# A change to a kernel

A Trainium2 kernel in raw Bass. Each change is traced through the code before it is run; then its result is given, and at the end why.

## The inputs

From the reference program:

~~~python
D_MODEL = 1024
BATCH = 1
SEQ = 256
DEPTH = 2
MEM_LEN = 256
XA_HEADS = 4
XA_HEAD_DIM = D_MODEL // XA_HEADS
D_FF = 256 * ((8 * D_MODEL // 3 + 255) // 256)
BRANCH_W = D_MODEL // 2
S5_GROUP = 16
S5_GROUPS = BRANCH_W // S5_GROUP
S5_STATE = 64
LRU_HEADS = 8
LRU_HEAD_DIM = BRANCH_W // LRU_HEADS
LRU_CONV = 4
LRU_C = 8.0
RW_HEAD_DIM = 64
RW_HEADS = BRANCH_W // RW_HEAD_DIM
RW_DECAY_RANK = 64
RW_A_RANK = 64
RW_GATE_RANK = 128
RW_COLS = 3 * BRANCH_W + RW_DECAY_RANK + RW_A_RANK + RW_GATE_RANK
N_BRANCH = 3
IN_COLS = BRANCH_W + 2 * BRANCH_W + RW_COLS + N_BRANCH * D_MODEL
IN_SPLITS = [BRANCH_W, 2 * BRANCH_W, 3 * BRANCH_W, 3 * BRANCH_W + RW_COLS]
RW_SPLITS = [BRANCH_W, 2 * BRANCH_W, 3 * BRANCH_W, 3 * BRANCH_W + RW_DECAY_RANK,
             3 * BRANCH_W + RW_DECAY_RANK + RW_A_RANK]
ALPHA = (2 * DEPTH) ** 0.25
BETA = (8 * DEPTH) ** -0.25
LN_EPS = 1e-5
RW_GN_EPS = 64e-5
kernel_name = "hybrid_s5_rglru_rwkv7_deepnorm_trunk"
~~~

The reference program's inputs, by name, type and shape:

~~~text
x: float32 [1, 256, 1024]
mem: float32 [1, 256, 1024]
ffn1_wg: float32 [2, 1024, 2816]
ffn1_wu: float32 [2, 1024, 2816]
ffn1_wd: float32 [2, 2816, 1024]
ln1_g: float32 [2, 1024]
ln1_b: float32 [2, 1024]
w_in: float32 [2, 1024, 6400]
s5_lam_re: float32 [2, 32, 64]
s5_lam_im: float32 [2, 32, 64]
s5_log_dt: float32 [2, 32]
s5_b_re: float32 [2, 32, 64, 16]
s5_b_im: float32 [2, 32, 64, 16]
s5_c_re: float32 [2, 32, 16, 64]
s5_c_im: float32 [2, 32, 16, 64]
s5_d: float32 [2, 512]
s5_glu_w1: float32 [2, 512, 1024]
s5_glu_w2: float32 [2, 512, 1024]
lru_conv_w: float32 [2, 4, 512]
lru_conv_b: float32 [2, 512]
lru_wa: float32 [2, 8, 64, 64]
lru_ba: float32 [2, 512]
lru_wx: float32 [2, 8, 64, 64]
lru_bx: float32 [2, 512]
lru_lambda: float32 [2, 512]
lru_w_out: float32 [2, 512, 1024]
rw_mu: float32 [2, 1792]
rw_w0: float32 [2, 512]
rw_w_up: float32 [2, 64, 512]
rw_a0: float32 [2, 512]
rw_a_up: float32 [2, 64, 512]
rw_g_up: float32 [2, 128, 512]
rw_k_k: float32 [2, 512]
rw_k_a: float32 [2, 512]
rw_r_k: float32 [2, 8, 64]
rw_ln_g: float32 [2, 512]
rw_ln_b: float32 [2, 512]
rw_w_out: float32 [2, 512, 1024]
mix_w_out: float32 [2, 1024, 1024]
ln2_g: float32 [2, 1024]
ln2_b: float32 [2, 1024]
xa_wq: float32 [2, 1024, 1024]
xa_wkv: float32 [2, 1024, 2048]
xa_wo: float32 [2, 1024, 1024]
ln3_g: float32 [2, 1024]
ln3_b: float32 [2, 1024]
ffn2_wg: float32 [2, 1024, 2816]
ffn2_wu: float32 [2, 1024, 2816]
ffn2_wd: float32 [2, 2816, 1024]
ln4_g: float32 [2, 1024]
ln4_b: float32 [2, 1024]
~~~

## The kernel

This version passes the check below. Parts that the changes do not touch are left out, as marked.

~~~python
from contextlib import ExitStack
import concourse.bass as bass
import numpy as np
from concourse import mybir
ALU = mybir.AluOpType
ACT = mybir.ActivationFunctionType
AX = mybir.AxisListType
F32 = mybir.dt.float32
F32R = mybir.dt.float32r
P = 128
D = 1024
T = 256
# ... lines 13 to 15 left out
W = 512
NF = F // P
ND = D // P
NW = W // P
NT = T // P
# ... lines 21 to 27 left out
RWT = 14
# ... lines 29 to 32 left out
RAW = 6
SPLIT = 3
PIECE = 1024
# ... lines 36 to 51 left out
    at, where = start, {}
# ... lines 53 to 93 left out
def plan():
    zs = [("z", j) for j in (0, 1, 6, 7, 8, 9, 10, 11, 12, 2, 3, 4, 5)]
    mid = [("gate", j) for j in range(4)] + [("w1", 0), ("w2", 0), ("w1", 1), ("w2", 1)]
    mid += [("gate", j) for j in range(4, 8)] + [("lru", 0), ("lru", 1)] + [("gate", j) for j in range(8, 12)]
    mid += [("memT", 0)] + [("k", j) for j in range(4)] + [("v", 0), ("rw", 0), ("rw", 1), ("v", 1)]
# ... lines 99 to 102 left out
BANKS_OF = {"rowsT": 1, "memT": 4, "cT": 2, "bT": 4, "k0": 1, "s5o": 1, "g0": 1, "u0": 1, "g1": 1, "u1": 1, "z": 1, "gate": 1, "w1": 2, "w2": 2,
            "lru": 2, "rw": 2, "k": 1, "v": 1, "q": 1, "attn": 1}
NOT_WEIGHTS = ("attn", "rowsT", "cT", "bT", "k0", "s5o", "memT")
PLAN = plan()
# ... lines 107 to 121 stand in the diff
ZORD = [x[1] for x in PLAN if x[0] == "z"]
def trunk(nc, io, consts, out):
    with ExitStack() as ctx:
        cursor = [(nc.sbuf_base + 63) // 32 * 32]
        def sb(name, n, dtype=F32):
            t = nc.alloc_sbuf_tensor_at(name, [P, n], dtype, offset=cursor[0])
            cursor[0] += 4 * n
            return t, cursor[0] - 4 * n
        def rounded(name, place, at, *dims):
            n = 1
            for d in dims:
                n *= d
            return view(nc.alloc_sbuf_tensor_at(name, [P, n], F32R, offset=place + 4 * at), 0, *dims)
        per_layer, layer = {}, [0]
        def sem(name, n=None):
            s = nc.alloc_semaphore(name)
            per_layer[s.name] = n
            return s
        def at(s, n):
            return s, layer[0] * per_layer[s.name] + n
        raw, raw_at = sb("ring_raw", RAW * PIECE)
        ring_lo = nc.alloc_sbuf_tensor_at("ring_lo", [P, RAW * PIECE], F32R, offset=raw_at)
        ring_hi, _ = sb("ring_hi", SPLIT * PIECE, F32R)
        xtok_t, _ = sb("x_tok", NT * D)
        xTh_t, _ = sb("xT_hi", ND * T, F32R)
# ... lines 147 to 153 stand in the diff
        small, _ = sb("small", 512)
        wgate, _ = sb("lru_gate_weights", 2 * NW * P)
        ups, _ = sb("up_weights", 2 * W)
        bT, _ = sb("s5_b", 2 * NW * P)
        cT, _ = sb("s5_c", 2 * NW * P)
        def view(region, at, *dims):
            n = 1
            for d in dims:
                n *= d
            v = region[:, at:at + n]
            if len(dims) == 1:
                return v
            names = "abcd"[:len(dims)]
            return v.rearrange(f"p ({' '.join(names)}) -> p {' '.join(names)}",
                               **{x: d for x, d in zip(names[1:], dims[1:])})
# ... lines 169 to 180 left out
        xT = [view(xTh_t, 0, ND, T), view(xTl_t, 0, ND, T)]
        hT = [rounded("hT_hi", a_at, 0, 2 * HELD, T), rounded("hT_lo", w_at, 6144, 2 * HELD, T)]
# ... lines 183 to 187 left out
        oT = [rounded("oT_hi", a_at, 4096, ND, T), rounded("oT_lo", w_at, 8192, ND, T)]
# ... lines 189 to 197 left out
        memT = [rounded("memT_hi", r_at, 0, ND, M), rounded("memT_lo", r_at, 2048, ND, M)]
        kmT = view(reg_r, 4096, ND, M)
        vm = view(reg_r, 6144, 2, D)
        zu = view(reg_z, 0, NW, T)
# ... lines 202 to 211 stand in the diff
        c_bd = [view(reg_z, 2048 + 512 * i, NW, P) for i in range(2)]
        rot = [view(reg_z, 3072 + 1024 * i, NS // 2, H) for i in range(3)]
        prow = view(reg_z, 6144, 2, P)
        W_ = view(reg_z, 1024, NQ, C)
        Y_ = view(reg_z, 2048, 2, NQ // 2, C)
        V_ = view(reg_z, 3072, 2, NQ // 2, C)
        yT = view(reg_z, 1024, NW, T)
# ... lines 219 to 221 left out
        wk = [view(work, 4096 + 1024 * i, NW, T) for i in range(4)]
# ... lines 223 to 239 left out
        merged_r = [rounded("merged_hi", w_at, 5120, ND, T), rounded("merged_lo", w_at, 7168, ND, T)]
# ... lines 241 to 271 left out
        upper = ctx.enter_context(nc.psum_tensor("banks4to7", [P, 2048], F32))
# ... lines 273 to 279 left out
        def rota(kind, j, b=0):
# ... lines 281 to 291 left out
        s_w = [sem(f"weights_loaded{i}") for i in range(RAW)]
# ... lines 293 to 333 left out
        s_fwd = sem("s5_rotated", 8)
        s_back = sem("s5_rotated_back", 8)
# ... lines 336 to 341 stand in the diff
        s_lth = sem("lru_tanh", 4)
        s_lq = sem("lru_square", 1)
        s_lm = sem("lru_multiplier", 1)
        s_yl = sem("lru_y", 4)
# ... lines 346 to 361 left out
        s_ops = sem("rwkv_operands", 1)
# ... lines 363 to 367 left out
        s_N = sem("rwkv_N", 5)
        s_Nb = sem("rwkv_N_masked", 6)
# ... lines 370 to 393 left out
        s_yrw = sem("rwkv_gated", 1)
# ... lines 395 to 414 left out
        def released(item, b):
            kind, j = item
            if kind in ("g0", "u0"):
                return s_h, j + 1
            if kind in ("g1", "u1"):
# ... lines 420 to 436 left out
            if kind == "w2":
                return s_glu, 2 * j + b + 1
            if kind == "w1":
                return s_m, 2 * j + b + 1
            if kind == "lru":
                return s_m, 4 + 2 * j + b + 1
            if kind == "rw":
# ... lines 444 to 453 left out
        def source(l, kind, j, m):
# ... lines 455 to 461 stand in the diff
                w = {"d0": "ffn1_wd", "d1": "ffn2_wd", "mix": "mix_w_out", "wo": "xa_wo"}[kind]
# ... lines 463 to 465 left out
            w, c0 = {"g0": ("ffn1_wg", 0), "u0": ("ffn1_wu", 0), "g1": ("ffn2_wg", 0), "u1": ("ffn2_wu", 0),
# ... lines 467 to 469 left out
        def slot(ring, i, nk, cols):
            return ring[:, i * PIECE:i * PIECE + nk * cols].rearrange("p (k n) -> p k n", k=nk)
        def number(kind, j, m, l=None):
            return (layer[0] if l is None else l) * len(PIECES) + INDEX[(kind, j, m)]
        def loaded(eng, n):
            eng.wait_ge(s_w[n % RAW], 16 * (n // RAW + 1))
        def raw_flat(n):
            return raw[:, (n % RAW) * PIECE:(n % RAW + 1) * PIECE]
        def lo_flat(n):
            return ring_lo[:, (n % RAW) * PIECE:(n % RAW + 1) * PIECE]
        def hi_flat(f):
            return ring_hi[:, (f % SPLIT) * PIECE:(f % SPLIT + 1) * PIECE]
        def split_index(kind, j, m=1, ahead=0, l=None, further=True):
            i = min(SPLIT_AT[number(kind, j, m, l)] + ahead, len(SPLITS) - 1)
            if further and i + 1 < len(SPLITS) and SPLITS[i + 1] == SPLITS[i] + 1:
# ... lines 485 to 493 left out
            def mark(self, ins, s):
                ins.then_inc(s, 1)
                self.n[s.name] = self.n.get(s.name, 0) + 1
                return self.n[s.name]
            def then(self, ins, s=None):
                s = s or self.chain
                self.eng.wait_ge(s, self.mark(ins, s))
        block = ctx.enter_context(nc.Block())
        @block.sync
        def _(sp):
# ... lines 504 to 543 left out
            def piece(l, n):
                kind, j, m = PIECES[n]
                n += l * len(PIECES)
                if n >= RAW:
                    sp.wait_ge(s_piece, n - RAW + 1)
                src, nk, cols = source(l, kind, j, m)
                sp.dma_start(slot(raw, n % RAW, nk, cols), src).then_inc(s_w[n % RAW], 16)
            for l in range(L):
                params = parameters(l)
                if l == 0:
                    for n in range(RAW):
# ... lines 555 to 558 left out
                    for n in range(RAW, len(PIECES)):
                        piece(0, n)
                        for dst, src, s in params[4 * (n - RAW):4 * (n - RAW + 1)]:
                            sp.dma_start(dst, src).then_inc(s, 16)
                else:
                    for n in range(len(PIECES)):
                        piece(l, n)
                        for dst, src, s in params[4 * n:4 * n + 4]:
                            sp.dma_start(dst, src).then_inc(s, 16)
# ... lines 568 to 572 left out
        def _(pe):
            mm = nc.tensor.matmul
            def claim(kind, j, b=0):
                r = ROTA_AT[((kind, j), b)]
                if r >= 4:
                    pe.wait_ge(*at(*released(*ROTA[r - 4])))
                elif layer[0]:
                    s, v = released(*max((x for x in ROTA if ROTA_AT[x] % 4 == r), key=ROTA_AT.get))
                    pe.wait_ge(*at(s, v - per_layer[s.name]))
                return banks[r % 4]
            def take(kind, j, m):
                n = number(kind, j, m)
                who, i = LO_AT[n]
                pe.wait_ge(s_lo[who], i + 1)
                _, nk, cols = source(0, kind, j, m)
                return [slot(ring_hi, SPLIT_AT[n] % SPLIT, nk, cols), slot(ring_lo, n % RAW, nk, cols)]
            def mm3(o, a, b, first, last, **kw):
                mm(o, a[0], b[0], start=first, stop=False, **kw)
# ... lines 591 to 604 stand in the diff
                    o = banks[rota(kind, j)]
                    w = take(kind, j, m)
                    for i, k in enumerate(range(ND) if kind == "k" else (4, 5, 0, 1, 6, 7, 2, 3)):
                        if ready is not None and i % 2 == 0:
                            ready(k // 2)
                        last = mm3(o[:, m * T:(m + 1) * T], [x[:, k, :] for x in w], [x[:, k, :] for x in src],
                                   i == 0, i == ND - 1)
                last.then_inc(s_piece, 1)
            def first_chunk(kind, j, n):
                o, order = claim(kind, j), (4, 5, 6, 7, 0, 1, 2, 3)
                ws = []
                for m in range(2):
                    ws.append(take(kind, j, m))
                    for i, k in enumerate(order):
# ... lines 619 to 625 left out
                        for w in ws[m]:
                            mm(o[:, m * T:(m + 1) * T], w[:, k, :], xT[0][:, k, :], start=(m == 0 and i == 0 and w is ws[0][0]),
                               stop=False, skip_group_check=True)
                for m in range(2):
                    for i, k in enumerate(order):
# ... lines 631 to 637 left out
                        last = mm(o[:, m * T:(m + 1) * T], ws[m][0][:, k, :], xT[1][:, k, :], start=False,
                                  stop=(i == ND - 1), skip_group_check=True)
                    last.then_inc(s_piece, 1)
            def by_channel(kind, j, src, ready=None):
                half_chunk(kind, j, 0, src, ready)
                half_chunk(kind, j, 1, src)
            def token_piece(kind, j, m, src, first):
                w = take(kind, j, m)
                for t in range(NT):
                    for h in range(2):
                        last = mm3(banks[4 + 2 * t + h][:, :], [x[:, held(kind, j) + m, t * P:(t + 1) * P] for x in src],
# ... lines 649 to 707 left out
            def turn_bc(kind, bs):
                for b in bs:
                    o, src = claim(kind, 0, b), (c_bd if kind == "cT" else b_bd)[b]
# ... lines 711 to 732 left out
            for l in range(L):
# ... lines 734 to 794 left out
                while zq:
                    if len(zq) == 1:
                        pe.wait_ge(*at(s_fwd, 8))
                        pe.wait_ge(*at(s_lora_in, 2))
                        for t in range(NW):
                            last = mm(bank(4 + t // 2, 2, T)[:, t % 2, :], ups[0:C, t * P:(t + 1) * P],
                                      lora_in[0:C, 0, :], start=True, stop=True)
                        last.then_inc(s_lora, 1)
                        for t in range(NW):
                            last = mm(bank(6 + t // 2, 2, T)[:, t % 2, :], ups[C:P, t * P:(t + 1) * P],
# ... lines 805 to 808 left out
                def gate(j):
                    by_channel("gate", j, xT)
# ... lines 811 to 813 left out
                for i in range(NW * NT):
                    last = mm(banks[4][:, 2 * i:2 * i + 2], kk_sq[:, i // NT, i % NT * P:i % NT * P + P],
                              const("half_state"), start=True, stop=True)
                last.then_inc(s_ss, 1)
                half_chunk("gate", 1, 0, xT)
                for t in range(NW):
                    last = mm(bank(6 + t // 2, 2, T)[:, t % 2, :], ups[:, W + t * P:W + (t + 1) * P],
                              lora_in[:, 1, :], start=True, stop=True)
                last.then_inc(s_lora, 1)
                half_chunk("gate", 1, 1, xT)
                pe.wait_ge(*at(s_nrr, 1))
                for i in range(NW * NT):
                    t, b = i // NT, i % NT
                    for h in range(2):
                        last = mm(bank(4 + t // 2, 2, T)[C * h:C * h + C, t % 2, b * P:b * P + P],
# ... lines 829 to 833 left out
                for h in range(2):
                    last = mm(banks[6 + h][:, :], const("heads"), rk[:, 2 * h:2 * h + 2, :], start=True, stop=True)
                last.then_inc(s_bon, 1)
                gate(3)
                pe.wait_ge(*at(s_ops, 1))
                pe.wait_ge(*at(s_bonr, 1))
                for q in range(NQ):
# ... lines 841 to 848 stand in the diff
                    t, c = q // NC, q % NC
                    a = V_AT + t * (T + 1) + 1 + C * c - C
# ... lines 851 to 857 stand in the diff
                for g in range(2):
                    for t in range(NW):
# ... lines 860 to 871 stand in the diff
                        q = 4 * g + i
                        for par in range(2):
                            r = slice(C * par, C * par + C)
                            last = mm(banks[4 + 2 * (g % 2) + par][:, i * P:(i + 1) * P], BK[r, q // NC, q % NC, :, :],
                                      AR[r, q // NC, q % NC, :, :], start=True, stop=True)
                    last.then_inc(s_G, 1)
                def turned_product(par, q, o):
                    r = slice(C * par, C * par + C)
                    return mm(o, BK[r, q // NC, q % NC, 0, :], AR[r, q // NC, q % NC, 0, :], start=True, stop=True)
                pe.wait_ge(*at(s_Ge, 6))
                for q in range(0, NQ, 2):
# ... lines 883 to 889 stand in the diff
                    for par in range(2):
                        last = turned_product(par, q, banks[6 - 2 * par + q // 8][C * par:C * par + C,
# ... lines 892 to 898 stand in the diff
                        r = slice(C * par, C * par + C)
                        last = mm(banks[6 - 2 * par + q // 8][r, (q % 8) * C:(q % 8 + 1) * C],
                                  AR[r, q // NC, q % NC, 0, :], BK[r, q // NC, q % NC, 0, :], start=True, stop=True)
# ... lines 902 to 908 stand in the diff
                        for par, qp in ORDER:
                            r, q = slice(C * par, C * par + C), 2 * k + qp
                            last = mm(banks[4 + par][C * qp:C * qp + C, k * C:k * C + C], M_[r, q, :], W_[r, q, :],
# ... lines 912 to 914 left out
                def solve_W():
                    for k in range(NQ // 2):
                        for par, qp in ORDER:
                            r = slice(C * qp, C * qp + C)
                            last = mm(banks[6 + qp][C * par:C * par + C, k * C:k * C + C], V_[r, par, k, :],
# ... lines 920 to 922 left out
                def solve_V(par):
                    for k in range(NQ // 2):
                        for qp in range(2):
                            r = slice(C * qp, C * qp + C)
                            last = mm(banks[4 + 2 * par + qp][r, k * C:k * C + C], Y_[r, par, k, :], V_[r, par, k, :],
# ... lines 928 to 930 left out
                def solve_last():
                    for k in range(NQ // 2):
                        for par, qp in ORDER:
                            r = slice(C * qp, C * qp + C)
                            last = mm(banks[6 + qp][C * par:C * par + C, k * C:k * C + C], Y_[r, par, k, :],
                                      V_[r, par, k, :], start=True, stop=True)
                            if k == NQ // 2 - 1 and (par, qp) in ORDER[2:]:
# ... lines 938 to 944 stand in the diff
                    else:
                        pe.wait_ge(*at(s_Va, 2 * i - 1))
                        pe.wait_ge(*at(s_Vd, 2 * i - 1))
                    solve_Y()
                    kind, j, src = fill[i]
                    half_chunk(kind, j, 0, src)
# ... lines 951 to 956 left out
                    if i == 4:
                        solve_last()
                        half_chunk(kind, j, 1, src)
                    else:
                        solve_W()
                        solve_V(0)
                        half_chunk(kind, j, 1, src)
# ... lines 964 to 968 left out
                for c in range(NC):
                    if c >= 1:
                        pe.wait_ge(*at(s_ye, 2 * c))
                    for h in range(8):
# ... lines 973 to 975 left out
                        last = mm(banks[4 + par][r, t * C:(t + 1) * C], G[:, 2 * q + par, 0:C], SV[:, c, h, :],
                                  start=(t == 0), stop=(c == 0), skip_group_check=True)
                    if c >= 1:
                        pe.wait_ge(*at(s_S, c))
                        for h in range(8):
                            t, par = h // 2, h % 2
                            r = slice(C * par, C * par + C)
                            last = mm(banks[4 + par][r, t * C:(t + 1) * C], AR[r, t, c, 0, :], S0[c % 2][r, t, :],
                                      start=False, stop=True, skip_group_check=True)
                    last.then_inc(s_U, 1)
                    half_chunk("gate", 8 + c, 0, xT)
# ... lines 987 to 995 left out
                    if c < NC - 1:
                        for h in range(8):
                            t, par = h // 2, h % 2
                            r = slice(C * par, C * par + C)
                            last = mm(banks[7][r, t * C:(t + 1) * C], BKtok[:, t * NC + c, C * par:C * par + C],
                                      SV[:, c, h, :], start=True, stop=True)
                        last.then_inc(s_Sn, 1)
                    for h in range(8):
# ... lines 1004 to 1007 left out
                        last = mm(o, SV[:, c, h, :], G[:, 2 * q + par, C:P], start=(t == 0), stop=(c == 0),
                                  skip_group_check=True)
                    if c >= 1:
                        for h in range(8):
                            t, par = h // 2, h % 2
                            r = slice(C * par, C * par + C)
                            last = mm(banks[4 + par][r, 256 + t * C:256 + (t + 1) * C], S0[c % 2][r, t, :],
# ... lines 1015 to 1017 left out
                for h in range(2):
                    last = mm(banks[4 + h][:, :], const("heads"), yT[:, 2 * h:2 * h + 2, :], start=True, stop=True)
                last.then_inc(s_mean, 1)
                pe.wait_ge(*at(s_memld, 16))
                os = [claim("memT", 0, b) for b in range(4)]
# ... lines 1023 to 1028 left out
                def memory_values(j):
                    o = claim("v", j)
                    for m in range(2):
                        w = take("v", j, m)
                        for t in range(2):
                            for k in range(ND // 2):
                                last = mm3(o[:, t * 256:(t + 1) * 256],
# ... lines 1036 to 1039 left out
                by_channel("k", 0, memT, lambda b: pe.wait_ge(*at(s_memTl, b + 1)))
                pe.wait_ge(*at(s_ysq, 1))
                for h in range(2):
                    last = mm(banks[6 + h][:, :], const("heads"), wk[1][:, 2 * h:2 * h + 2, :], start=True, stop=True)
                last.then_inc(s_var, 1)
# ... lines 1045 to 1053 stand in the diff
                    pe.wait_ge(*at(s_ml, j + 1))
                    by_token("mix", j, merged_r, j == 0, j == 3)
# ... lines 1056 to 1058 left out
                def scores(h):
# ... lines 1060 to 1062 left out
                    o = claim("attn", h)
                    for t in range(NT):
                        for d in range(2):
                            last = mm(o[:, t * M:(t + 1) * M], qT[:, 2 * h + d, t * P:(t + 1) * P],
# ... lines 1067 to 1075 left out
                def values(h):
                    pe.wait_ge(*at(s_pTe, h + 1))
                    for d in range(2):
                        for m in range(2):
                            last = mm(banks[rota("attn", h)][:, d * T:(d + 1) * T], vm[:, m, (2 * h + d) * P:(2 * h + d + 1) * P],
                                      attn_pT[:, h, m, :], start=(m == 0), stop=(m == 1))
                    last.then_inc(s_o, 1)
                first_chunk("q", 0, 1)
                by_channel("q", 1, xT)
                scores(0)
                by_channel("q", 2, xT)
                scores(1)
                by_channel("q", 3, xT)
# ... lines 1089 to 1091 left out
                values(0)
# ... lines 1093 to 1114 left out
        def _(act):
            st = Steps(act, c_act)
            def f(o, i, func, **kw):
                return nc.scalar.activation(o, i, func, **kw)
            hi_at = [0]
            def hi_to(kind, j, m=1, ahead=0, l=None, further=True):
                while hi_at[0] <= split_index(kind, j, m, ahead, l, further):
                    i = hi_at[0]
                    if i >= SPLIT:
                        act.wait_ge(s_piece, SPLITS[i - SPLIT] + 1)
                    loaded(act, SPLITS[i])
                    st.mark(f(hi_flat(i), raw_flat(SPLITS[i]), ACT.Copy), s_hi)
                    hi_at[0] += 1
# ... lines 1128 to 1162 left out
            for b in range(2):
                act.wait_ge(s_preT, 3 + b)
                f(xT[0][:, 2 * b:2 * b + 2, :], bank(4 + b, 2, T), ACT.Copy).then_inc(s_preA, 1)
            for l in range(L):
# ... lines 1167 to 1200 left out
                def ln_weights(n):
                    if n or layer[0]:
                        act.wait_ge(*at(s_xg, 2 * NT * n))
                    if n == 1:
                        act.wait_ge(*at(s_yrw, 1))
# ... lines 1206 to 1221 left out
                for j in ZORD:
                    hi_to("z", j, ahead=1)
                    done_chunk(act, "z", j)
                    func = ACT.Gelu_apprx_tanh if j in (4, 5) else ACT.Copy
# ... lines 1226 to 1230 left out
                    if j == ZORD[0]:
                        act.wait_ge(*at(s_k0, 1))
                        st.mark(f(k0T.rearrange("p t c -> p (t c)"), banks[rota("k0", 0)][:, 0:P], ACT.Copy), s_bce)
# ... lines 1234 to 1252 left out
                for h in range(2):
                    st.mark(f(gRW[:, 2 * h:2 * h + 2, :], bank(6 + h, 2, T), ACT.Copy), s_lora_a)
# ... lines 1255 to 1261 left out
                for t in range(NW):
                    st.mark(f(rk[:, t, :], rk[:, t, :], ACT.Copy, scale=pc("r_k", t)), s_rks)
                hi_to("gate", 3)
                for t in range(NW):
# ... lines 1266 to 1271 stand in the diff
                    for b in range(2):
                        if j:
                            act.wait_ge(*at(s_m, b + 1))
                        st.mark(f(glu[:, 2 * b:2 * b + 2, :], bank(rota("w2", j, b), 2, T), ACT.Sigmoid), s_glu)
# ... lines 1276 to 1299 stand in the diff
                for i in range(5):
# ... lines 1301 to 1310 stand in the diff
                    act.wait_ge(*at(s_V, 4 * i + 1))
                    st.mark(f(V_[0:C, 0], bank(4, 8, C)[0:C], ACT.Copy), s_Va)
                    if i < 2:
# ... lines 1314 to 1319 stand in the diff
                    hi_to("gate", 8 + c)
                    act.wait_ge(*at(s_Sa, c + 1))
                    for par in range(2):
                        ins = f(SV[0:C, c, par::2, :], bank(6 + par, 2, NW, C)[0:C, 1], ACT.Copy)
# ... lines 1324 to 1326 left out
                    if c == 0:
                        done_chunk(act, "lru", 1)
                        act.dma_start(memtok, io["mem"][0].rearrange("(t p) d -> p t d", p=P)).then_inc(s_memld, 16)
                    act.wait_ge(*at(s_y, c + 1))
                    for par in range(2):
                        r = slice(C * par, C * par + C)
                        st.mark(f(yT[r, :, C * c:C * c + C], bank(4 + par, 2, NW, C)[r, 1], ACT.Copy), s_ye)
                hi_to("k", 0)
                for b in range(4):
                    act.wait_ge(*at(s_memT, b + 1))
                    st.mark(f(memT[0][:, 2 * b:2 * b + 2, :], bank(rota("memT", 0, b), 2, M), ACT.Copy), s_memTe)
                def k_evac(j):
                    done_chunk(act, "k", j)
                    st.mark(f(kmT[:, 2 * j:2 * j + 2, :], bank(rota("k", j), 2, M), ACT.Copy), s_kv)
                def v_evac(j):
                    done_chunk(act, "v", j)
                    st.mark(f(vm[:, :, 256 * j:256 * j + 256], bank(rota("v", j), 2, 256), ACT.Copy), s_kv)
                def merged_hi(j):
                    act.wait_ge(*at(s_m, 8 + j + 1))
                    st.mark(f(merged_r[0][:, 2 * j:2 * j + 2, :], merged[:, 2 * j:2 * j + 2, :], ACT.Copy), s_mh)
                act.wait_ge(*at(s_yc, 1))
                st.mark(f(wk[1], wk[0], ACT.Square), s_ysq)
                hi_to("k", 1)
                act.wait_ge(*at(s_var, 1))
                for h in range(2):
                    ins = f(wk[2][:, 2 * h:2 * h + 2, :], bank(6 + h, 2, T), ACT.Sqrt, bias=GNE, scale=1.0 / C)
                st.mark(ins, s_gnr)
                k_evac(0)
                for j in range(1, 4):
# ... lines 1356 to 1362 stand in the diff
                merged_hi(1)
                hi_to("v", 1)
# ... lines 1365 to 1368 left out
                hi_to("v", 2, 0, further=False)
                normalise(1, 0)
                hi_to("v", 2, 1, further=False)
                normalise(1, 1)
                hi_to("v", 3, 0, further=False)
                v_evac(2)
                hi_to("v", 3, 1, further=False)
# ... lines 1376 to 1386 left out
                def q_evac(j):
                    done_chunk(act, "q", j)
                    st.mark(f(qT[:, 2 * j:2 * j + 2, :], bank(rota("q", j), 2, T), ACT.Copy), s_q)
                def p_evac(h):
                    act.wait_ge(*at(s_pT, h + 1))
                    st.mark(f(attn_pT[:, h, :, :], bank(rota("attn", h), 2, T), ACT.Copy), s_pTe)
                def o_hi(h):
                    act.wait_ge(*at(s_o, h + 1))
                    st.mark(f(oT[0][:, 2 * h:2 * h + 2, :], bank(rota("attn", h), 2, T), ACT.Copy), s_oh)
# ... lines 1396 to 1441 left out
        def _(dve):
# ... lines 1443 to 1446 left out
            def lo_to(kind, j, m=1, ahead=0, l=None, further=True):
                while lo_at[0] <= split_index(kind, j, m, ahead, l, further):
                    i = lo_at[0]
                    if LO_AT[SPLITS[i]][0] == "dve":
                        dve.wait_ge(s_hi, i + 1)
                        n = SPLITS[i]
                        st.mark(tt(lo_flat(n), raw_flat(n), hi_flat(i), ALU.subtract), s_lo["dve"])
                    lo_at[0] += 1
# ... lines 1455 to 1503 left out
            for b in (2, 3):
                dve.wait_ge(s_preT, b - 1)
                v.tensor_copy(xT[0][:, 2 * b:2 * b + 2, :], bank(4 + b, 2, T)).then_inc(s_preD, 1)
            for b in (2, 3, 0, 1):
# ... lines 1508 to 1512 left out
                tt(xT[1][:, sl, :], bank(4 + b, 2, T), xT[0][:, sl, :], ALU.subtract).then_inc(s_preX, 1)
# ... lines 1514 to 1598 left out
            for l in range(L):
# ... lines 1600 to 1615 left out
                def s5_half(t, b, piece):
                    sl = slice(4 * t + b, 4 * t + b + 3, 2)
                    cs, sn = (x[:, sl, :].unsqueeze(2).to_broadcast([P, 2, 2, H]) for x in (cosT, sinT))
                    src = upper[:, :].rearrange("p (h b c) -> p h b c", h=2, b=2)[:, :, b, 0:T]\
# ... lines 1620 to 1776 left out
                def lru(t):
                    st.then(v.tensor_tensor_scan(h_[:, t, :], a_[:, t, :], gi_[:, t, :], 0.0, ALU.mult, ALU.add))
                    st.then(tt(ly[:, t, :], h_[:, t, :], ly[:, t, :], ALU.mult), s_yl)
# ... lines 1780 to 1791 left out
                lo_to("gate", 4, 0, further=False)
                merge(2)
                lo_to("gate", 4, further=False)
# ... lines 1795 to 1802 left out
                lo_to("gate", 5, 0, further=False)
                dve.wait_ge(*at(s_lm, 1))
                st.then(tt(gi_, gi_, th_, ALU.mult))
                for i in range(5):
# ... lines 1807 to 1810 left out
                    if i < 3:
                        lo_to("gate", 5 + i, further=False)
                    if i < 2:
                        lru(2 * i)
                        lru(2 * i + 1)
# ... lines 1816 to 1821 stand in the diff
                    dve.wait_ge(*at(s_W, 2 * i + 2))
                    st.mark(v.tensor_copy(W_[:, 0::2, :], bank(6, 8, C)), s_Wd)
                    dve.wait_ge(*at(s_V, 4 * i + 2))
                    st.mark(v.tensor_copy(V_[C:P, 0], bank(5, 8, C)[C:P]), s_Vd)
                    dve.wait_ge(*at(s_V, 4 * i + 4))
# ... lines 1827 to 1834 stand in the diff
                        r = slice(C * par, C * par + C)
                        st.mark(v.tensor_copy(Usb[r], bank(4 + par, 2, NW, C)[r, 0]), s_Ue)
                    lo_to("gate", 8 + c, further=False)
                    if c < NC - 1:
                        dve.wait_ge(*at(s_Sn, c + 1))
                        pcb = pC[:, :, c:c + 1].to_broadcast([P, NW, C])
                        src, new = bank(7, 2, NW, C)[:, 0], S0[(c + 1) % 2]
                        if c:
                            st.then(tt(new, src, S0[c % 2], ALU.add))
                            st.then(tt(new, new, pcb, ALU.mult), s_S)
                        else:
                            st.then(tt(new, src, pcb, ALU.mult), s_S)
                        lo_to("gate", 9 + c, 0, further=False)
                lo_to("k", 0)
                dve.wait_ge(*at(s_mean, 1))
                yc, sd = wk[0], wk[2]
# ... lines 1851 to 1854 left out
                for b in range(4):
                    dve.wait_ge(*at(s_memTe, b + 1))
                    sl = slice(2 * b, 2 * b + 2)
                    st.mark(tt(memT[1][:, sl, :], bank(rota("memT", 0, b), 2, M), memT[0][:, sl, :], ALU.subtract),
# ... lines 1859 to 1870 left out
                st.then(tt(yc, yc, gRW, ALU.mult), s_yrw)
                def merged_lo(j):
# ... lines 1873 to 1878 stand in the diff
                merged_lo(0)
                merged_lo(1)
# ... lines 1881 to 1887 left out
                lo_to("v", 2, 0, further=False)
# ... lines 1889 to 1903 left out
                def o_evac(h):
# ... lines 1905 to 1907 left out
                    st.mark(tt(oT[1][:, sl, :], bank(rota("attn", h), 2, T), oT[0][:, sl, :], ALU.subtract), s_oe)
# ... lines 1909 to 1938 left out
        def _(pool):
# ... lines 1940 to 1967 left out
            def piece_lo(kind, j, m, l=None):
                n = number(kind, j, m, l)
                i = SPLIT_AT[n]
                pool.wait_ge(s_hi, i + 1)
                st.then(tt(lo_flat(n), raw_flat(n), hi_flat(i), ALU.subtract), s_lo["pool"])
# ... lines 1973 to 1978 left out
            for l in range(L):
# ... lines 1980 to 1998 left out
                for i in range(4):
# ... lines 2000 to 2002 left out
                    st.then(tt(bt_tmp[0], bt_tmp[0], bt_tmp[1], ALU.add if i % 2 else ALU.subtract))
# ... lines 2004 to 2019 left out
                st.then(tt(o_im, c_tmp[0], c_tmp[1], ALU.subtract), s_c1)
# ... lines 2021 to 2024 left out
                st.then(g.memset(zrw[:, :, 0:1], 0.0), s_zz)
# ... lines 2026 to 2033 stand in the diff
                    hidden_lo(1, j)
                ln(3, ("g0", 0, 0, l + 1) if l + 1 < L else None)
# ... lines 2036 to 2057 left out
~~~

## The check

Each version is built for the chip and then run in the instruction-level simulator with its race detector on. The run must end, and the outputs must be finite and agree with the reference within bounds. A version can fail by a data race, a semaphore race, a deadlock, NaN or inf, wrong values, a read of memory that it has not written, or a refusal by the build. The simulator fills memory that was never written with NaN and refuses most reads of bytes that still belong to an earlier tile.

## Change 1, to the kernel above

~~~diff
--- before.py
+++ after.py
@@ -107,15 +107,15 @@
 FFN_KINDS = "gud"
 PIECES = [(kind, j, m) for kind, j in PLAN if kind not in NOT_WEIGHTS for m in range(2)]
 INDEX = {x: n for n, x in enumerate(PIECES)}
-PLAIN = ("w1", "w2", "lru", "rw")
-POOL_LO = [("g0", 0, 0), ("g1", 0, 0), ("z", 0, 0)]
+SQUARE = ("w1", "w2", "lru", "rw")
+POOL_LO = [(k, j, m) for k in ("w1", "w2", "lru") for j in range(2) for m in range(2)]
+POOL_LO += [("g0", 0, 0), ("g1", 0, 0), ("z", 0, 0)]
 SPLIT_AT = {}
 LO_AT = {}
 for _n, _x in enumerate(PIECES * L):
-    if _x[0] not in PLAIN:
-        _who = "pool" if _x in POOL_LO else "dve"
-        SPLIT_AT[_n] = len(SPLIT_AT)
-        LO_AT[_n] = (_who, sum(w == _who for w, _ in LO_AT.values()))
+    _who = "pool" if _x in POOL_LO else "dve"
+    SPLIT_AT[_n] = len(SPLIT_AT)
+    LO_AT[_n] = (_who, sum(w == _who for w, _ in LO_AT.values()))
 SPLITS = list(SPLIT_AT)
 ROTA = [(x, b) for x in PLAN for b in range(BANKS_OF.get(x[0], 0))]
 ROTA_AT = {x: n for n, x in enumerate(ROTA)}
@@ -147,7 +147,7 @@
         xTl_t, _ = sb("xT_lo", ND * T, F32R)
         reg_a, a_at = sb("region_a", 6144)
         reg_r, r_at = sb("region_r", 8192)
-        reg_z, _ = sb("region_z", 4 * T + RWT * (T + 1) + 4 * (T + 3) + 4 * T + 6)
+        reg_z, z_at = sb("region_z", 4 * T + RWT * (T + 1) + 4 * (T + 3) + 4 * T + 6)
         work, w_at = sb("work", 10240)
         cst, _ = sb("constants", (NCONST + 7) // 8 * 8)
         pcol, _ = sb("param_columns", 2 * P)
@@ -202,10 +202,14 @@
         zu2 = view(reg_z, 0, NW, H, 2)
         zrw = view(reg_z, 1024, RWT, T + 1)
         V_AT = 1024 + 8 * (T + 1)
-        LX_AT = 1024 + RWT * (T + 1)
+        LX_AT = 1024 + RWT * (T + 1) + 2
         lx = view(reg_z, LX_AT, NW, T + 3)
-        ly = view(reg_z, LX_AT + NW * (T + 3), NW, T)
+        LY_AT = LX_AT + NW * (T + 3) + 4
+        ly = view(reg_z, LY_AT, NW, T)
         memtok = view(reg_z, LX_AT, 2, D)
+        zu_r = [rounded("zu_hi", z_at, 1028 + 4 * (T + 1), NW, T), rounded("zu_lo", z_at, 0, NW, T)]
+        ly_r = [rounded("ly_hi", z_at, LX_AT, NW, T), rounded("ly_lo", z_at, LY_AT, NW, T)]
+        yc_r = [rounded("yc_hi", w_at, 9216, NW, T), rounded("yc_lo", w_at, 4096, NW, T)]
         b_raw = [view(reg_z, 256 * i, NS, 16) for i in range(2)]
         c_raw = [view(reg_z, 512 + 256 * i, NW, C) for i in range(2)]
         b_bd = [view(reg_a, 2048 + 512 * i, NW, P) for i in range(4)]
@@ -336,6 +340,9 @@
         s_y5 = sem("s5_y", 4)
         s_y5d = sem("s5_y_plus_du", 4)
         s_ys5 = sem("s5_gelu", 4)
+        s_zuh, s_zul = sem("s5_gelu_hi", 1), sem("s5_gelu_lo", 1)
+        s_lyh, s_lyl = sem("lru_y_hi", 1), sem("lru_y_lo", 1)
+        s_ych, s_ycl = sem("rwkv_gated_hi", 1), sem("rwkv_gated_lo", 1)
         s_conv = sem("lru_conv", 4)
         s_lg = sem("lru_gates_product", 2)
         s_lga = sem("lru_gates_act", 12)
@@ -455,7 +462,7 @@
             def rows(w, k0, nk, c0, n):
                 part = w[l, bass.ds(k0 * P, nk * P), bass.ds(c0, n)]
                 return part.rearrange("(k p) n -> p k n", p=P), nk, n
-            if kind in PLAIN:
+            if kind in SQUARE:
                 w = {"w1": "s5_glu_w1", "w2": "s5_glu_w2", "lru": "lru_w_out", "rw": "rw_w_out"}[kind]
                 return rows(io[w], 0, NW, 512 * j + 256 * m, 256)
             if kind in ("d0", "d1", "mix", "wo"):
@@ -591,14 +598,12 @@
                 mm(o, a[0], b[1], start=False, stop=False, **kw)
                 return mm(o, a[1], b[0], start=False, stop=last, **kw)
             def half_chunk(kind, j, m, src, ready=None):
-                if kind in PLAIN:
-                    n = number(kind, j, m)
-                    loaded(pe, n)
-                    w, o = slot(raw, n % RAW, NW, 256), claim(kind, j, m)
+                if kind in SQUARE:
+                    w, o = take(kind, j, m), claim(kind, j, m)
                     for c in range(2):
                         for k in range(NW):
-                            last = mm(o[:, c * T:(c + 1) * T], w[:, k, c * P:(c + 1) * P], src[:, k, :],
-                                      start=(k == 0), stop=(k == NW - 1))
+                            last = mm3(o[:, c * T:(c + 1) * T], [x[:, k, c * P:(c + 1) * P] for x in w],
+                                       [x[:, k, :] for x in src], k == 0, k == NW - 1)
                 else:
                     if m == 0:
                         claim(kind, j)
@@ -841,8 +846,8 @@
                     last = nc.tensor.transpose(banks[4 + q // 4][:, (q % 4) * P:(q % 4 + 1) * P],
                                                BK[:, q // NC, q % NC, :, :], ident)
                 last.then_inc(s_tok, 1)
-                pe.wait_ge(*at(s_ys5, NW))
-                by_channel("w1", 0, zu)
+                pe.wait_ge(*at(s_zul, 1))
+                by_channel("w1", 0, zu_r)
                 pe.wait_ge(*at(s_toke, 2))
                 pe.wait_ge(*at(s_tokv, 2))
                 for q in range(NQ):
@@ -851,7 +856,7 @@
                     last = nc.tensor.transpose(banks[4 + q // 4][:, (q % 4) * P:(q % 4 + 1) * P],
                                                reg_z[:, a:a + P], ident)
                 last.then_inc(s_tok, 1)
-                by_channel("w2", 0, zu)
+                by_channel("w2", 0, zu_r)
                 pe.wait_ge(*at(s_toke, 4))
                 pe.wait_ge(*at(s_tokv, 4))
                 pe.wait_ge(*at(s_conv, NW))
@@ -860,12 +865,12 @@
                         last = mm(bank(4 + 2 * g + t // 2, 2, T)[:, t % 2, :], view(wgate, 512 * g, NW, P)[:, t, :],
                                   xc[:, t, :], start=True, stop=True)
                     last.then_inc(s_lg, 1)
-                half_chunk("w1", 1, 0, zu)
+                half_chunk("w1", 1, 0, zu_r)
                 for g in range(4):
                     if g == 0:
                         pe.wait_ge(*at(s_lga, 8))
                     if g == 2:
-                        half_chunk("w1", 1, 1, zu)
+                        half_chunk("w1", 1, 1, zu_r)
                     if g >= 2:
                         pe.wait_ge(*at(s_Ge, 2 * (g - 1)))
                     for i in range(4):
@@ -883,7 +888,7 @@
                     for par, qp in ((0, 0), (1, 1), (0, 1), (1, 0)):
                         last = turned_product(par, q + qp, banks[4 + par][C * qp:C * qp + C, q // 2 * C:q // 2 * C + C])
                 last.then_inc(s_N, 1)
-                half_chunk("w2", 1, 0, zu)
+                half_chunk("w2", 1, 0, zu_r)
                 pe.wait_ge(*at(s_Ge, 8))
                 pe.wait_ge(*at(s_Nb, 2))
                 for q in range(NQ):
@@ -892,7 +897,7 @@
                                                                                  (q % 8) * C:(q % 8 + 1) * C])
                         if q == NQ - 1:
                             last.then_inc(s_N, 1)
-                half_chunk("w2", 1, 1, zu)
+                half_chunk("w2", 1, 1, zu_r)
                 pe.wait_ge(*at(s_Nb, 4))
                 for q in range(NQ):
                     for par in range(2):
@@ -902,7 +907,7 @@
                         if q == NQ - 1:
                             last.then_inc(s_N, 1)
                 gate(4)
-                fill = [("gate", 5, xT), ("gate", 6, xT), ("gate", 7, xT), ("lru", 0, ly), ("lru", 1, ly)]
+                fill = [("gate", 5, xT), ("gate", 6, xT), ("gate", 7, xT), ("lru", 0, ly_r), ("lru", 1, ly_r)]
                 ORDER = ((0, 0), (1, 1), (0, 1), (1, 0))
                 def solve_Y():
                     for k in range(NQ // 2):
@@ -938,7 +943,7 @@
                                 last.then_inc(s_V, 1)
                 for i in range(5):
                     if i == 3:
-                        pe.wait_ge(*at(s_yl, NW))
+                        pe.wait_ge(*at(s_lyl, 1))
                     if i == 0:
                         pe.wait_ge(*at(s_Me, 1))
                         pe.wait_ge(*at(s_Wi, 1))
@@ -1045,9 +1050,9 @@
                 for j in range(1, 4):
                     by_channel("k", j, memT)
                 memory_values(0)
-                pe.wait_ge(*at(s_yrw, 1))
-                by_channel("rw", 0, wk[0])
-                by_channel("rw", 1, wk[0])
+                pe.wait_ge(*at(s_ycl, 1))
+                by_channel("rw", 0, yc_r)
+                by_channel("rw", 1, yc_r)
                 memory_values(1)
                 pe.wait_ge(*at(s_gnr, 1))
                 for j in range(4):
@@ -1266,6 +1271,10 @@
                     act.wait_ge(*at(s_y5d, t + 1))
                     st.mark(f(zu[:, t, :], zu[:, t, :], ACT.Gelu_apprx_tanh), s_ys5)
                 gate_evac(2)
+                act.wait_ge(*at(s_ops, 1))
+                act.wait_ge(*at(s_ys5, NW))
+                st.mark(f(zu_r[0], zu, ACT.Copy), s_zuh)
+                hi_to("w1", 0, further=False)
                 gate_evac(3)
                 def glu_sigmoid(j):
                     done_chunk(act, "w2", j)
@@ -1276,24 +1285,29 @@
                 act.wait_ge(*at(s_tok, 1))
                 for b in range(2):
                     st.mark(f(BKtok[:, 4 * b:4 * b + 4, :], bank(4 + b, 4, P), ACT.Copy), s_toke)
+                hi_to("w2", 0, further=False)
                 act.wait_ge(*at(s_tok, 2))
                 for b in range(2):
                     st.mark(f(SV[C:P, :, 2 * b:2 * b + 2, :], bank(4 + b, 4, 2, C)[C:P], ACT.Copy), s_toke)
+                hi_to("w1", 1, 0, further=False)
                 glu_sigmoid(0)
-                hi_to("gate", 4, 0)
+                hi_to("w1", 1, further=False)
                 for g in range(2):
                     act.wait_ge(*at(s_lg, g + 1))
                     for t in range(NW):
                         st.mark(f((a_, gi_)[g][:, t, :], bank(4 + 2 * g + t // 2, 2, T)[:, t % 2, :], ACT.Sigmoid,
                                   bias=pc("bx" if g else "ba", t)), s_lga)
+                hi_to("w2", 1, 0, further=False)
                 act.wait_ge(*at(s_lga, 4))
                 for t in range(NW):
                     st.mark(f(th_[:, t, :], a_[:, t, :], ACT.Tanh, scale=sp8[:, t:t + 1]), s_lth)
                 act.wait_ge(*at(s_lth, 4))
                 for t in range(NW):
                     st.mark(f(a_[:, t, :], a_[:, t, :], ACT.Exp, scale=sp8n[:, t:t + 1]), s_lga)
+                hi_to("w2", 1, further=False)
                 act.wait_ge(*at(s_lq, 1))
                 st.mark(f(th_, th_, ACT.Sqrt), s_lm)
+                hi_to("gate", 4, 0)
                 glu_sigmoid(1)
                 hi_to("gate", 5, 0)
                 gate_evac(4)
@@ -1301,10 +1315,12 @@
                     if i < 3:
                         hi_to("gate", 5 + i)
                     if i == 3:
-                        hi_to("gate", 8)
+                        hi_to("lru", 0, further=False)
                     if i == 4:
+                        hi_to("lru", 1, further=False)
                         act.wait_ge(*at(s_V, 17))
                         st.mark(f(X_[:, 1::2, :], bank(7, 8, C), ACT.Copy), s_Va)
+                        hi_to("gate", 8, 0, further=False)
                         break
                     act.wait_ge(*at(s_W, 2 * i + 1))
                     st.mark(f(W_[:, 1::2, :], bank(7, 8, C), ACT.Copy), s_Wa)
@@ -1314,6 +1330,12 @@
                         hi_to("gate", 6 + i, 0)
                     if i < 3:
                         gate_evac(5 + i)
+                    if i == 2:
+                        act.wait_ge(*at(s_yl, NW))
+                        st.mark(f(ly_r[0], ly, ACT.Copy), s_lyh)
+                        hi_to("lru", 0, 0, further=False)
+                    if i == 3:
+                        hi_to("lru", 1, 0, further=False)
                     act.wait_ge(*at(s_V, 4 * i + 3))
                     st.mark(f(V_[0:C, 1], bank(6, 8, C)[0:C], ACT.Copy), s_Va)
                 for c in range(NC):
@@ -1356,7 +1378,10 @@
                     hi_to("k", j, ahead=1)
                     k_evac(j)
                 hi_to("v", 0)
+                act.wait_ge(*at(s_yrw, 1))
+                st.mark(f(yc_r[0], wk[0], ACT.Copy), s_ych)
                 v_evac(0)
+                hi_to("rw", 0, further=False)
                 ln_weights(1)
                 hi_to("v", 1, 0)
                 merged_hi(0)
@@ -1816,6 +1841,7 @@
                     if i == 4:
                         dve.wait_ge(*at(s_V, 18))
                         st.mark(v.tensor_copy(X_[:, 0::2, :], bank(6, 8, C)), s_Vd)
+                        lo_to("gate", 8, 0, further=False)
                         for k in range(4, 8):
                             merge(k)
                         break
@@ -1827,8 +1853,6 @@
                     st.mark(v.tensor_copy(V_[C:P, 1], bank(7, 8, C)[C:P]), s_Vd)
                     if i < 2:
                         lo_to("gate", 6 + i, 0, further=False)
-                    if i == 3:
-                        lo_to("gate", 8, further=False)
                 for c in range(NC):
                     dve.wait_ge(*at(s_U, c + 1))
                     for par in range(2):
@@ -1873,6 +1897,9 @@
                     dve.wait_ge(*at(s_mh, j + 1))
                     sl = slice(2 * j, 2 * j + 2)
                     st.mark(tt(merged_r[1][:, sl, :], merged[:, sl, :], merged_r[0][:, sl, :], ALU.subtract), s_ml)
+                lo_to("v", 0, further=False)
+                dve.wait_ge(*at(s_ych, 1))
+                st.mark(tt(yc_r[1], wk[0], yc_r[0], ALU.subtract), s_ycl)
                 lo_to("v", 1, 0)
                 merge(8)
                 merge(9)
@@ -2026,8 +2053,19 @@
                 st.then(g.memset(lx[:, :, 0:3], 0.0), s_zz)
                 pool.wait_ge(*at(s_nrm, 1))
                 st.then(tt(kkn, kkn, NEG_HALF.to_broadcast([P, 2 * NT * NW]), ALU.pow), s_nrr)
+                pool.wait_ge(*at(s_zuh, 1))
+                st.then(tt(zu_r[1], zu, zu_r[0], ALU.subtract), s_zul)
+                for j in range(2):
+                    for k in ("w1", "w2"):
+                        piece_lo(k, j, 0)
+                        piece_lo(k, j, 1)
                 pool.wait_ge(*at(s_Nb, 4))
                 st.then(tt(M_, M_, const("eye2").unsqueeze(1).to_broadcast([P, NQ, C]), ALU.add), s_Me)
+                pool.wait_ge(*at(s_lyh, 1))
+                st.then(tt(ly_r[1], ly, ly_r[0], ALU.subtract), s_lyl)
+                for j in range(2):
+                    piece_lo("lru", j, 0)
+                    piece_lo("lru", j, 1)
                 ln(1)
                 ln(2, ("g1", 0, 0))
                 for j in range(NF // 2):
~~~

### Trace

1. The diff, in order.
- `SQUARE` replaces `PLAIN`. Every piece now gets `SPLIT_AT` and `LO_AT`; w1, w2 and lru go to the pool, rw to dve.
- `reg_z` exposes `z_at`. `LX_AT` moves by 2, `LY_AT` is new, and `zu_r`, `ly_r`, `yc_r` are F32R pairs over region_z and work.
- Six semaphores are added, each with one increment per layer.
- `source` changes only the name it tests.
- `half_chunk` uses `take` and `mm3`.
- PE uses `zu_r`, `ly_r`, `yc_r` and waits on `s_zul`, `s_lyl`, `s_ycl`.
- ACT gains three rounding copies and more `hi_to` calls; `hi_to("gate", 4, 0)` and gate 8 move later.
- DVE moves the gate 8 lo and adds the yc residual.
- Pool adds the zu and ly residuals and twelve `piece_lo` calls.

2. Do pool's lo counts match its program order? The plan has w1 0, w2 0, w1 1, w2 1, later lru 0, lru 1. Pool runs `for j ... for k in ("w1", "w2")` with m = 0, 1, then lru, then `ln(2, ("g1", 0, 0))`. The order is the same. `lo_to` on DVE skips pool entries without waiting, which closes this.

3. Does the three-slot `ring_hi` deadlock around w1 and w2? Hi of piece i needs piece i-3 finished.
- `hi_to("gate", 3)` may now go further to w1 (0,0), since pieces are adjacent; that needs gate (2,1).
- w1 (0,1) needs gate (3,0), which PE runs before its `s_ops` wait.
- w1 (1,0) needs w1 (0,1). w1 (1,1) needs w2 (0,0) and follows `glu_sigmoid(0)`.
- w2 (1,0) needs w2 (0,1). w2 (1,1) needs w1 (1,0), which PE runs before `pe.wait_ge(*at(s_lga, 8))`.
- Gate (4,0) needs w1 (1,1), run at g == 2.

No cycle appears in the printed lines. ACT now waits on `s_lq` before `hi_to("gate", 4, 0)`; where DVE raises `s_lq` relative to its gate 4 lo is left out, so that edge stays open.

4. The lru fill. At i = 2 ACT copies ly after `s_yl` reaches 4; DVE runs `lru` at i = 0 and 1. lru (0,0) needs gate (6,1), (0,1) needs gate (7,0), (1,0) needs gate (7,1), (1,1) needs lru (0,0), which PE runs in i = 3. Gate (8,0) needs lru (0,1), also i = 3. DVE asks for gate (8,0) only at i = 4. This closes.

5. The rw section. rw (0,0) needs k (3,1); rw (0,1) needs v (0,0); rw (1,0) needs v (0,1). DVE does `lo_to("v", 0, further=False)` before it waits for `s_ych`, so PE can run `memory_values(0)`. rw (1,1) needs rw (0,0) and v (1,0) needs rw (0,1); both follow `s_ycl` and DVE's rw lo pieces in order. No cycle. yc_hi at work 9216..10240 lies above `merged_lo` (7168..9216) and wk[3] (ending 8192); what else may live there (`gRW`, the LN weights) is left out.

6. Bounds of region_z. The size is 1024 + 14*257 + 4*259 + 1024 + 6 = 6688. LX_AT = 1024 + 3598 + 2 = 4624, and lx ends at 5660. LY_AT = 5664, and ly ends at 6688, exactly the end. memtok ends at 6672. ly_hi is 4624..5648, clear of ly. The memtok DMA follows `done_chunk(act, "lru", 1)`, after PE's reads. In bounds and ordered.

7. zu_hi: 1028 + 4*257 = 2056, length 1024, so 2056..3080. It covers zrw rows 4 to 7, and `V_AT` = 1024 + 8*257 = 3080, so the v rows are untouched. The copy waits for `s_ops`. The first v transpose reads from a = 3081 - 64 = 3017 and takes zu_hi columns as its discarded half; PE waited on `s_zul` first, and only `[C:P]` is kept. That closes.

8. Which other views share 2056..3080? NC = 4, NQ = 16, C = 64.
- `W_` is 1024..2048: clear.
- `Y_` is 2048..3072: overlaps.
- `V_` is `view(reg_z, 3072, ...)`, 3072..4096: overlaps in 3072..3079, the last eight time columns of `zu_hi[:, 3, :]`.

The matmul readers are every w1 and w2 half chunk, the last being `half_chunk("w2", 1, 1, zu_r)`.

9. When is `Y_` first written? `solve_Y` fills banks 4 and 5 at i = 0, after w2 (1,1) in PE order, and matmuls complete in program order, as the Trainium skill's TensorE page states. If `Y_` is filled from that result, it is ordered.

10. When is `V_` first written? The first N product goes to `banks[4 + par][C * qp:..., q // 2 * C...]`: partition half qp, then par, then k. That is the layout of `V_[r, par, k, :]` with r from qp. The second and third products have the (par, q) layout of `M_` and `W_`. The solver needs M, W and V at i = 0. Before `solve_Y` PE waits there for `s_Me` and `s_Wi`; what covers V is left out. The evacuation statement itself is left out, but its result must leave banks 4 and 5 before `pe.wait_ge(*at(s_Nb, 2))` passes, and both region_z views with this layout overlap zu_hi.

11. Is that write ordered after the zu_hi reads? PE does `last.then_inc(s_N, 1)`, then `half_chunk("w2", 1, 0, zu_r)`, then waits `s_Nb` >= 2, and later runs `half_chunk("w2", 1, 1, zu_r)`. The evacuation can start on `s_N` = 1, while w2 (1,0) streams columns 3072..3079. Nothing printed makes it wait for w2. Before the change these chunks read zu at 0..1024, clear of `V_`. For w2 (1,1) the order is worse: the write precedes the read, so hi columns would hold N values.

12. Operand checks. Hi and lo weights and sources are F32R in each `mm3`. Pool's subtracts touch SBUF only. In-place zu_lo, ly_lo and yc_lo subtract elementwise at equal addresses. `o` is one claimed bank with the same start pattern as before. No refusal appears.

13. Ranking. The strongest fault is zu_hi's eight-column overlap with `V_`, written after `s_N` = 1 while w2 (1,0) still reads. It rests on an unseen evacuation target inferred from bank layout and waits. The race detector would meet it before any output comparison. The `s_lq` order and the contents of work at 9216 remain lesser unknowns. The forecast is a data race in SBUF.

Verdict before the run: it fails with a data race (chance of passing: 36 in 100).

### Result

The version failed with a data race.

~~~text
RaceCondition: Single-core race (core 0)
WRITE(region_z_57) without proper synchronization with prior op READ(zu_hi_72) which is PE instruction #2730, but this WRITE is only synchronized with PE instructions through #2720.
Prior Instruction I-4081 :  PE Matmult out=[dt.float32@bank1_set:[[512, 128], [1, 256]]] in=[dt.float32r@zu_hi_72_set+768:[[1024, 128], [1, 256]], dt.float32r@ring_hi_51_set+1792:[[3072, 128], [1, 128]]] start_tensor_calc=False stop_tensor_calc=False tile_size=(128, 128) tile_position=(0, 0) 
Current Instruction I-17777 : DVE TensorTensor wait:S[rwkv_N]>=1 out=[dt.float32@region_z_57_set+3072:[[6688, 128], [1, 512]]] in=[dt.float32@banks4to7_set:[[2048, 128], [1, 512]], dt.float32@constants_59_set+448:[[1488, 128], [0, 8], [1, 64]]] op=AluOpType.mult  update:S[rwkv_N_masked]++1
~~~

## Trying a fix

Steps 8, 10 and 11 found it: DVE's masked write on `rwkv_N` 1 at region_z 3072 is `V_`; PE #2730 reads `zu_hi_72` row 3 (+768), columns 2824..3080. Moving `zu_hi` to 2048..3072 separates them; a wait would not save `half_chunk("w2", 1, 1, zu_r)`.

~~~diff
--- before.py
+++ after.py
@@ -208,5 +208,5 @@
         ly = view(reg_z, LY_AT, NW, T)
         memtok = view(reg_z, LX_AT, 2, D)
-        zu_r = [rounded("zu_hi", z_at, 1028 + 4 * (T + 1), NW, T), rounded("zu_lo", z_at, 0, NW, T)]
+        zu_r = [rounded("zu_hi", z_at, 1024 + 4 * T, NW, T), rounded("zu_lo", z_at, 0, NW, T)]
         ly_r = [rounded("ly_hi", z_at, LX_AT, NW, T), rounded("ly_lo", z_at, LY_AT, NW, T)]
         yc_r = [rounded("yc_hi", w_at, 9216, NW, T), rounded("yc_lo", w_at, 4096, NW, T)]
~~~

`zu_hi` now ends where `V_` begins and starts where `W_` ends; only `Y_` shares it, filled after `solve_Y`. Columns 2048..2051 belong to zrw row 3, whose last reads likely precede `s_ops`, since PE uses `AR` on that wait. `s_lq` must precede `merge(2)`, which likely needs `glu_sigmoid(1)`, so that edge should close. The main risk left is another tenant, perhaps LN weights, at work 9216..10240 under `yc_hi`. Chance of passing: 58 in 100.

The patched version passed the check.

The pass confirms that moving `zu_hi` to 2048..3072 cures the fault: the reported pair now shares no byte. It adds no wait and gives up nothing of the change, though no run was made on a chip. "only `Y_` shares it" is false: `c_bd` and columns of zrw rows 3 to 7 lie there too. That row 3 is done by `s_ops`, the `s_lq` order, and that `Y_` is filled only after `solve_Y` were guesses at left-out lines; no race or deadlock showed.

## Why change 1 failed

The deciding rule comes from the message and the code: a wait orders a write only after the PE instructions that it covers. Before change 1 the w1 and w2 chunks read `zu` at 0..1023, clear of `V_`.

A chip would be harmed. By the code, PE waits for `s_Nb` >= 2 before the last w2 chunk, which therefore reads masked N products in eight columns of the hi part, whatever the timing of the reported pair.

The trace in hindsight. The forecast was right, and by the real cause. Steps 8 and 11 together decided it, and what they say of `V_` holds. Step 8's list of views is incomplete: `c_bd` and `rot[0]` are printed and also overlap 2056..3080, though the message names neither.

Step 10 rested on a left-out evacuation line. It inferred the target from the bank layout and the waits, and the message confirms it. Step 11's read of overwritten columns in w2 (1,1) follows from the printed order and the write in the message; it was not run to an output.

The patched version keeps the new waits and yc_hi at 9216. Its pass settles, for the simulator, the `s_lq` doubt of step 3 and the work-region doubt of step 5: neither fails the check. Step 5 is wrong that whatever else lives at work 9216..10240 is left out: `oT_lo`, at 8192..10240, is printed.

To carry over. When a change places a new view over a shared region, compute its start and end against every other view there. For each overlap, check that each write is ordered after the last reader of the data it replaces, including readers issued after the semaphore increment that the writer waits on.
